# A change to a kernel

A Trainium2 kernel in Tile. Each change is traced through the code before it is run; then its result is given, and at the end why.

## The inputs

From the reference program:

~~~python
D_MODEL = 1024
BATCH = 1
SEQ = 1024
DEPTH = 1
CHUNK = 64
HEAD_DIM = 64
CONV_GROUPS = 8
CONV_DIM = CONV_GROUPS * HEAD_DIM
RWKV_HEADS = 8
RWKV_DIM = RWKV_HEADS * HEAD_DIM
MIX_DIM = CONV_DIM + RWKV_DIM
CONV_K = 3
DECAY_RANK = 64
ICLR_RANK = 64
GATE_RANK = 160
D_FF = 2816
RWKV_COLS = 3 * RWKV_DIM + DECAY_RANK + ICLR_RANK + GATE_RANK
IN_COLS = 3 * CONV_DIM + RWKV_COLS
RMS_EPS = 1e-6
GN_EPS = HEAD_DIM * 1e-5
PLE_DIM = 256
SWA_HEADS = 8
SWA_KV_HEADS = 2
SWA_GROUP = SWA_HEADS // SWA_KV_HEADS
WINDOW = 128
SWA_BLOCK = WINDOW
FOX_HEADS = 8
FOX_BLOCK = 128
D_FF_2 = 4 * D_MODEL
N_BRANCH = 2
SWA_Q = SWA_HEADS * HEAD_DIM
SWA_KV = SWA_KV_HEADS * HEAD_DIM
FOX_W = FOX_HEADS * HEAD_DIM
GATE_W = N_BRANCH * D_MODEL
SPLIT_POINTS = tuple(np.cumsum([SWA_Q, SWA_KV, SWA_KV, FOX_W, FOX_W, FOX_W, FOX_HEADS]).tolist())
D_IN = SPLIT_POINTS[-1] + GATE_W
_drawn_inputs = setup_inputs
def setup_inputs(seed=0):
    out = dict(first_inputs(seed))
    for name, value in second_inputs(seed + 1).items():
        if name != "x":
            out[name + "_2"] = value
    return out
def setup_inputs(seed=0):
    import zlib
    import numpy as np
    out = dict(_drawn_inputs(seed))
    spreads = {}
    factors = {'w2': 3.13,
     'a0': 3.302,
     'k_k': 5.714,
     'k_a': 5.447,
     'lnx_w': 5.952,
     'lnx_b': 8.0,
     'post_mix_g': 3.338,
     'pre_ffn_g': 3.315,
     'ffn_conv_b': 5.706,
     'post_ffn_g': 4.714,
     'g_mix_2': 8.0,
     'swa_sinks_2': 8.0,
     'g_mlp_2': 4.219,
     'g_ple_2': 8.0,
     'g_final_2': 2.878}
    for name, (base, spread) in spreads.items():
        noise = np.random.default_rng([zlib.crc32(name.encode()), seed]).standard_normal(out[name].shape)
        drawn = base * np.exp(spread * noise) if base else spread * noise
        out[name] = __import__('jax').numpy.asarray(drawn.astype(out[name].dtype))
    for name, factor in factors.items():
        out[name] = (out[name] * factor).astype(out[name].dtype)
    return out
~~~

## The kernel

This version passes the check below. Parts that the changes do not touch are left out, as marked.

~~~python
import math
from contextlib import ExitStack
import numpy as np
import concourse.bass as bass
import concourse.tile as tile
from concourse import mybir
from concourse.masks import make_identity
from concourse._compat import with_exitstack
F32 = mybir.dt.float32
F32R = mybir.dt.float32r
AF = mybir.ActivationFunctionType
ALU = mybir.AluOpType
AX = mybir.AxisListType
PSUM = bass.MemoryType.PSUM
D = 1024
NB = 8
H = 512
DC = math.exp(-0.5)
NEG = -1.0e30
CH1 = (5, 5, 4, 4, 4)
CH2 = (5, 5, 5, 5, 4, 4, 4)
BUFS = dict(am=2, q=10, t=49, tg=4, mt=1, pr=1, nm=1, hst=2, xs=2, hw=2, wc=3, cd=2, sm=12, m4=8, edge=16)
PBUFS = dict(mm=4, sp=1, sc=2, sy=1)
class VecMap:
    def __init__(self, table):
        self.n, self.at = 0, {}
        for name, cols in table:
            self.at[name] = self.n
            self.n += cols
VM = VecMap((
# ... lines 31 to 35 left out
class Tiles:
    def __init__(self, pool, bufs):
        self.pool, self.bufs = pool, bufs
    def __call__(self, tag, shape, dt=F32, name=None):
        return self.pool.tile(shape, dt, tag=tag, name=name or tag, bufs=self.bufs[tag])
class Kernel:
    def __init__(self, ctx, tc, vec):
        nc = self.nc = tc.nc
        e = ctx.enter_context
        c = self.const = e(tc.tile_pool(name="const", bufs=1))
        self.wp = e(tc.tile_pool(name="wp", bufs=2))
        self.tiny_pool = e(tc.tile_pool(name="tiny", bufs=2))
        self.a = Tiles(e(tc.tile_pool(name="act", bufs=1)), BUFS)
        self.p = Tiles(e(tc.tile_pool(name="psum", bufs=1, space=PSUM)), PBUFS)
        self.dp = e(tc.tile_pool(name="dram", bufs=1, space=bass.MemoryType.DRAM))
        self.vec = c.tile([128, VM.n], F32, name="vec")
        nc.sync.dma_start(out=self.vec, in_=vec)
        self.ident = c.tile([128, 128], F32, name="ident")
        make_identity(nc, self.ident)
        self.ones = c.tile([128, 128], F32R, name="ones_r")
        nc.vector.tensor_scalar(out=self.ones, in0=self.ident, scalar1=0.0, scalar2=1.0, op0=ALU.mult, op1=ALU.add)
    def t(self, name, dt=F32, tag="t"):
        return self.a(tag, [128, H], dt, name)
    def q(self, name, dt=F32, shape=(128, 1024)):
        return self.a("q", list(shape), dt, name)
    def ps(self, tag, shape=(128, H), name=None):
        return self.p(tag, list(shape), F32, name or "ps_" + tag)
    def pair(self, tag="t", name="pr"):
        if tag == "q":
            x = self.q(name + "q", F32R, (128, 2, H))
            return x[:, 0], x[:, 1]
        return self.t(name + "h", F32R), self.t(name + "l", F32R)
    def dram(self, name, blocks):
        return self.dp.tile([blocks, 128, 1024], F32, name=name)
    def vc(self, name, i):
        c = VM.at[name] + i
        return self.vec[:, c:c + 1]
    def load(self, src, hf, name="ld", tag="t"):
        x = self.t(name, tag=tag)
        self.nc.sync.dma_start(out=x, in_=src[:, hs(hf)])
        return x
    def split(self, src, pair):
        self.nc.scalar.copy(out=pair[0], in_=src)
        self.nc.vector.tensor_tensor(out=pair[1], in0=src, in1=pair[0], op=ALU.subtract)
    def load_w(self, wd, m, kb=8, cols=128):
        nc = self.nc
        raw = self.wp.tile([128, kb, cols], F32, tag="wr", name="wr")
        hi = self.wp.tile([128, kb, cols], F32R, tag="wh", name="wh")
        lo = self.wp.tile([128, kb, cols], F32R, tag="wl", name="wl")
        nc.sync.dma_start(out=raw, in_=wd[m])
        nc.scalar.copy(out=hi, in_=raw)
        nc.vector.tensor_tensor(out=lo, in0=raw, in1=hi, op=ALU.subtract)
        return hi, lo
    def mm3(self, w, x, hf, kb, cols=128, c0=0, n=H):
        ps = self.ps("mm")[:cols, :n]
        for j in range(kb):
            xh, xl = x[j][hf]
            for i, (a, b) in enumerate(((w[0], xh), (w[0], xl), (w[1], xh))):
                self.nc.tensor.matmul(
                    ps, lhsT=a[:, j, :cols], rhs=b[:, c0:c0 + n],
                    start=j == 0 and i == 0, stop=j == kb - 1 and i == 2)
        return ps
    def dense(self, wd, m, x, kb=8, halves=(0, 1), cols=128):
        w = self.load_w(wd, m, kb, cols)
        for hf in halves:
            yield hf, self.mm3(w, x, hf, kb, cols)
    def newton_rsqrt(self, v, q):
        nc = self.nc
        s, y, u = [self.tiny_pool.tile([128, 16], F32, tag=f"tiny{i}", name=f"tiny{i}")[:, :q] for i in range(1, 4)]
        nc.scalar.activation(out=s, in_=v, func=AF.Sqrt)
        nc.vector.reciprocal(y, s)
        nc.vector.tensor_tensor(out=u, in0=y, in1=y, op=ALU.mult)
        nc.vector.tensor_tensor(out=u, in0=u, in1=v, op=ALU.mult)
        nc.vector.tensor_scalar(out=u, in0=u, scalar1=-0.5, scalar2=1.5, op0=ALU.mult, op1=ALU.add)
        nc.vector.tensor_tensor(out=y, in0=y, in1=u, op=ALU.mult)
        return y
    def bcast_rsqrt(self, src, scale, add, op1=ALU.add, tag="t"):
        nc = self.nc
        n = src.shape[-1]
        q = n // 32
        r = self.t("rs", tag=tag)[:, :n]
        nc.vector.transpose(out=r, in_=src)
        v = self.tiny_pool.tile([128, 16], F32, tag="tiny0", name="tiny0")[:, :q]
        nc.vector.tensor_scalar(
            out=v, in0=r.rearrange("p (a b) -> p a b", b=32)[:, :, 0:1].rearrange("p a b -> p (a b)"),
            scalar1=scale, scalar2=add, op0=ALU.mult, op1=op1)
        y = self.newton_rsqrt(v, q)
        nc.vector.transpose(
            out=r.rearrange("p (a b) -> p a b", b=32),
            in_=y.rearrange("p (a b) -> p a b", b=1).to_broadcast([128, q, 32]))
        return r
    def part_sum(self, x, lhs, tag="t", ptag="sp"):
        n = x.shape[-1]
        pr = self.t("smh", F32R, tag)[:, :n], self.t("sml", F32R, tag)[:, :n]
        self.split(x, pr)
        ps = self.ps(ptag)[:, :n]
        self.nc.tensor.matmul(ps, lhsT=lhs, rhs=pr[0], start=True, stop=False)
        self.nc.tensor.matmul(ps, lhsT=lhs, rhs=pr[1], start=False, stop=True)
        return ps
    def rstd(self, srcs):
        nc = self.nc
        n = srcs[0].shape[-1]
        acc = None
        for s in srcs:
            sq = self.t("sq")[:, :n]
            nc.scalar.activation(out=sq, in_=s, func=AF.Square)
            if acc is not None:
                nc.vector.tensor_tensor(out=sq, in0=acc, in1=sq, op=ALU.add)
            acc = sq
        return self.bcast_rsqrt(self.part_sum(acc, self.ones), 1.0 / D, 1e-6)
    def norm_to(self, src, gname):
        nc = self.nc
        r = self.rstd(src)
        out = []
        for j in range(NB):
            x = self.t("xn")
            nc.vector.scalar_tensor_tensor(
                out=x, in0=src[j], scalar=self.vc(gname, j), in1=r, op0=ALU.mult, op1=ALU.mult)
            pr = self.pair(name="x")
            self.split(x, pr)
            out.append(pr)
        return out
    def norm_add(self, src, gname, res_d, hf):
        nc = self.nc
        r = self.rstd(src)
        for j in range(NB):
            x = self.load(res_d[j], hf, "res")
            nc.vector.scalar_tensor_tensor(
                out=src[j], in0=src[j], scalar=self.vc(gname, j), in1=r, op0=ALU.mult, op1=ALU.mult)
            nc.vector.tensor_tensor(out=src[j], in0=src[j], in1=x, op=ALU.add)
    def spill(self, src, dst, hf):
        for j in range(NB):
            self.nc.scalar.dma_start(out=dst[j][:, hs(hf)], in_=src[j])
    def load_pairs(self, srcs, hf, name="y"):
        out = []
        for s in srcs:
            x = self.load(s, hf)
            pr = self.pair(name=name)
            self.split(x, pr)
            out.append(pr)
        return out
def hs(hf):
    return slice(H * hf, H * hf + H)
def halves(x0, x1):
    return [list(p) for p in zip(x0, x1)]
def one(x, hf):
    return [{hf: p} for p in x]
class Mixer:
    def __init__(self, k, a, ya_d, yb_d):
        self.k, self.w, self.ya_d, self.yb_d = k, a, ya_d, yb_d
        nc = k.nc
        c = k.const
        self.d = {n: k.dram("d_" + n, 4) for n in ("sig", "aa", "g", "k", "r", "v")}
        self.d_l = k.dp.tile([8, 2, 16, 32, 32], F32, name="d_l")
        self.d_m = k.dp.tile([8, 2, 16, 8, 4, 32], F32, name="d_m")
        self.d_n = k.dp.tile([8, 4, 32, 32, 8], F32, name="d_n")
        self.hst = {}
        self.omu = c.tile([128, 15], F32, name="omu")
        self.oka = c.tile([128, 4], F32, name="oka")
        for t, n, name in ((self.omu, 15, "shift_mu"), (self.oka, 4, "k_a")):
            v = k.vec[:, VM.at[name]:VM.at[name] + n]
            nc.vector.tensor_scalar(out=t, in0=v, scalar1=-1.0, scalar2=1.0, op0=ALU.mult, op1=ALU.add)
        bo = k.t("bo")[:, 0:128]
        nc.vector.memset(bo, 0.0)
        nc.vector.memset(bo[0:64, 0:64], 1.0)
        nc.vector.memset(bo[64:128, 64:128], 1.0)
        self.bone = c.tile([128, 128], F32R, name="bone")
        nc.vector.tensor_copy(self.bone, bo)
        self.bavg = c.tile([128, 128], F32R, name="bavg")
        nc.vector.tensor_scalar(out=self.bavg, in0=bo, scalar1=1.0 / 64, scalar2=None, op0=ALU.mult)
        self.cmask = c.tile([128, H], F32, name="cmask")
        nc.vector.memset(self.cmask, 1.0)
        nc.vector.memset(self.cmask[:, 0:449:64], 0.0)
        self.amask = c.tile([128, 128], F32, name="amask")
        nc.gpsimd.memset(self.amask, 1.0)
        for p in (0, 64):
            for c0, base in ((0, -1), (64, 0)):
                blk = self.amask[p:p + 64, c0:c0 + 64]
                nc.gpsimd.affine_select(
                    out=blk, in_=blk, pattern=[[1, 64]], compare_op=ALU.is_ge, fill=0.0, base=base,
                    channel_multiplier=-1)
        self.minit = c.tile([128, 8, 32], F32, name="minit")
        nc.vector.memset(self.minit, 0.0)
        for r in range(4):
            nc.vector.memset(
                self.minit[32 * r:32 * r + 32].rearrange("p a b -> p (a b)")[:, r:r + 7 * 36 + 1:36], 1.0)
    def mix(self, blocks, mc, rows=128):
        k = self.k
        nc = k.nc
        prev = None
        mu = k.vc("shift_mu", mc)[:rows]
        for hf, ps in blocks:
            o = k.t("mix")
            nc.scalar.activation(out=o[:rows], in_=ps, func=AF.Copy, scale=self.omu[:rows, mc:mc + 1])
            nc.vector.scalar_tensor_tensor(
                out=o[:rows, 1:], in0=ps[:, :-1], scalar=mu, in1=o[:rows, 1:], op0=ALU.mult, op1=ALU.add)
            if prev is not None:
                nc.vector.scalar_tensor_tensor(
                    out=o[:rows, 0:1], in0=prev, scalar=mu, in1=o[:rows, 0:1], op0=ALU.mult, op1=ALU.add)
            else:
                prev = k.a("m4", [128, 1], name="edge")[:rows]
                nc.scalar.copy(out=prev, in_=ps[:, H - 1:H])
            yield hf, o
    def lora(self, xn):
        k, w = self.k, self.w
        nc = k.nc
        wa, g0, g1 = {}, {}, {}
        for hf, t in self.mix(k.dense(w["w_in1"], 24, xn), 12):
            nc.scalar.activation(out=t[0:64], in_=t[0:64], func=AF.Tanh)
            wa[hf] = t
        for hf, t in self.mix(k.dense(w["w_in1"], 25, xn), 13):
            nc.scalar.activation(out=t, in_=t, func=AF.Sigmoid)
            g0[hf] = t
        for hf, t in self.mix(k.dense(w["w_in1t"], 0, xn, cols=32), 14, rows=32):
            nc.scalar.activation(out=t[:32], in_=t[:32], func=AF.Sigmoid)
            g1[hf] = t
        ws = [k.t(n) for n in ("wa_w", "g2a_w", "g2b_w")]
        nc.sync.dma_start(out=ws[0], in_=w["w2a2"])
        nc.sync.dma_start(out=ws[1], in_=w["g2a"])
        nc.sync.dma_start(out=ws[2][:32], in_=w["g2b"])
        for hf in range(2):
            for j in range(4):
                js = slice(128 * j, 128 * j + 128)
                for kind, name in enumerate(("sig", "aa", "g")):
                    ps = k.ps("sp", name="psl")
                    o = k.t("lo")
                    if kind < 2:
                        r = slice(64 * kind, 64 * kind + 64)
                        nc.tensor.matmul(ps, lhsT=ws[0][r, js], rhs=wa[hf][r], start=True, stop=True)
                        nc.scalar.activation(out=o, in_=ps, func=AF.Sigmoid, bias=k.vc(("w0", "a0")[kind], j))
                    else:
                        nc.tensor.matmul(ps, lhsT=ws[1][:, js], rhs=g0[hf], start=True, stop=False)
                        nc.tensor.matmul(ps, lhsT=ws[2][:32, js], rhs=g1[hf][:32], start=False, stop=True)
                        nc.scalar.copy(out=o, in_=ps)
                    nc.scalar.dma_start(out=self.d[name][j][:, hs(hf)], in_=o)
    def krv(self, j, xn):
        for n, b in (("k", 1), ("r", 0), ("v", 2)):
            for hf, t in self.mix(self.k.dense(self.w["w_in1"], 12 + 4 * b + j, xn), 4 * b + j):
                self.k.nc.scalar.dma_start(out=self.d[n][j][:, hs(hf)], in_=t)
    def conv(self, j, xn):
        k, w = self.k, self.w["w_in1"]
        nc = k.nc
        z, o = k.q("cz"), k.q("co")
        for hf, ps in k.dense(w, j, xn):
            nc.scalar.copy(out=z[:, hs(hf)], in_=ps)
        for hf, ps in k.dense(w, 8 + j, xn):
            nc.vector.tensor_tensor(out=z[:, hs(hf)], in0=z[:, hs(hf)], in1=ps, op=ALU.mult)
        cw = lambda i: k.vc("conv_a_w", 4 * i + j)
        nc.scalar.activation(out=o, in_=z, func=AF.Copy, scale=cw(2))
        nc.vector.scalar_tensor_tensor(
            out=o[:, 1:], in0=z[:, :-1], scalar=cw(1), in1=o[:, 1:], op0=ALU.mult, op1=ALU.add)
        nc.vector.scalar_tensor_tensor(
            out=o[:, 2:], in0=z[:, :-2], scalar=cw(0), in1=o[:, 2:], op0=ALU.mult, op1=ALU.add)
        for hf, ps in k.dense(w, 4 + j, xn):
            nc.vector.tensor_tensor(out=o[:, hs(hf)], in0=o[:, hs(hf)], in1=ps, op=ALU.mult)
        nc.scalar.dma_start(out=self.ya_d[j], in_=o)
    def pre(self, u):
        k = self.k
        nc = k.nc
        j, hf = u
        ui = 2 * j + hf
        d = self.d
        ch = lambda ap: ap.rearrange("p (c t) -> p c t", t=64)
        sig = k.load(d["sig"][j], hf, "sig")
        kt = k.load(d["k"][j], hf, "kt")
        aa = k.load(d["aa"][j], hf, "aa")
        rt = k.load(d["r"][j], hf, "rt")
        vt = k.load(d["v"][j], hf, "vt")
        cum = k.t("cum")
        nc.vector.tensor_tensor_scan(
            out=cum, data0=self.cmask, data1=sig, initial=0.0, op0=ALU.mult, op1=ALU.add)
        W, Wi = k.t("W"), k.t("Wi")
        nc.scalar.activation(out=W, in_=cum, func=AF.Exp, scale=-DC)
        nc.scalar.activation(out=Wi, in_=cum, func=AF.Exp, scale=DC)
        wc = k.a("wc", [128, 8])
        nc.scalar.copy(out=wc, in_=W[:, 63:512:64])
        sq = k.t("sq")
        nc.scalar.activation(out=sq, in_=kt, func=AF.Square, scale=k.vc("k_k", j))
        rn = k.bcast_rsqrt(k.part_sum(sq, self.bone), 1.0, 1e-24, op1=ALU.max)
        kk = k.t("kk")
        nc.vector.scalar_tensor_tensor(out=kk, in0=kt, scalar=k.vc("k_k", j), in1=rn, op0=ALU.mult, op1=ALU.mult)
        ar = k.q("ar", shape=(128, 8, 2, 64))
        bk = k.q("bk", shape=(128, 8, 2, 64))
# ... lines 319 to 325 left out
        nc.scalar.activation(out=aa, in_=aa, func=AF.Identity, scale=k.vc("k_a", j), bias=self.oka[:, j:j + 1])
        nc.vector.tensor_tensor(out=aa, in0=aa, in1=kt, op=ALU.mult)
        nc.vector.tensor_tensor(out=bk[:, :, 1, :], in0=ch(aa), in1=ch(Wi), op=ALU.mult)
        am = k.a("am", [128, 8, 2, 128], name="am")
        for g in range(2):
            for p in range(2):
                q = slice(64 * p, 64 * p + 64)
                ps = k.ps("sp", (128, 4, 128), "psA")
# ... lines 334 to 344 left out
        lt = k.q("lt", shape=(128, 32, 32))
        for r in range(4):
            nc.sync.dma_start(out=lt[32 * r:32 * r + 32], in_=d_l.rearrange("b u i t -> (b u) i t"))
        nc.vector.scalar_tensor_tensor(
            out=aa, in0=rt, scalar=k.vc("r_k", j), in1=aa, op0=ALU.mult, op1=ALU.mult)
        bv = k.t("bv")
        nc.vector.tensor_tensor(out=bv, in0=k.part_sum(aa, self.bone), in1=vt, op=ALU.mult)
        bt = k.q("bt", shape=(128, 8, 128))
        uv = k.q("uv", shape=(128, 8, 128))
        nc.gpsimd.memset(uv[0:64], 0.0)
        for g in range(2):
            ps = k.ps("sp", (128, 4, 128), "psB")
# ... lines 357 to 359 left out
        ps = k.ps("sp", (128, 4, 128), "psV")
# ... lines 361 to 365 left out
        mt = k.a("mt", [128, 8, 32])
        nc.vector.tensor_copy(mt, self.minit)
        pr = k.a("pr", [128, 8, 32])
# ... lines 369 to 376 left out
        nm = k.a("nm", [128, 32, 8])
# ... lines 378 to 383 left out
    def chain(self, u, st):
        k = self.k
        nc = k.nc
        j, hf = u
        ar, am, bt, uv, wcs, bv, d_n = st
        amu = am.rearrange("p c h t -> p (c h) t")
        tr = k.a("t", [64, 16, 4, 8], name="tr")
        for r in range(4):
            nc.sync.dma_start(out=tr[0:32, :, r], in_=d_n[r, 0:16].rearrange("u t s -> t u s"))
        ps = k.ps("sc", (128, 16, 32), "psR")
# ... lines 394 to 397 left out
        nc.scalar.copy(out=tr[32:64].rearrange("p u r s -> p u (r s)"), in_=ps[32:64])
        ps = k.ps("sc", (128, 16, 32), "psT")
# ... lines 400 to 403 left out
        nc.scalar.copy(out=amu[0:32, :, 32:64], in_=ps[0:32])
        hst = k.a("hst", [128, 9, 64])
        if hf:
            nc.sync.dma_start(out=hst[:, 0], in_=self.hst[j])
        psy = k.ps("sy", (128, 8, 64), "psy")
        for c in range(8):
            first = hf == 0 and c == 0
            ps = k.ps("sc", (128, 64), "psX")
# ... lines 412 to 420 left out
            ps = k.ps("sc", (128, 128), "psU")
# ... lines 422 to 425 left out
            ps = k.ps("sc", (128, 64), "psH")
# ... lines 427 to 442 left out
        if not hf:
            self.hst[j] = k.dp.tile([128, 64], F32, name="d_h")
            nc.sync.dma_start(out=self.hst[j], in_=hst[:, 8])
        return psy, bv
    def post(self, u, psy, bv):
        k = self.k
        nc = k.nc
        j, hf = u
        y = k.t("y", tag="tg")
        nc.scalar.copy(out=y, in_=psy.rearrange("p c t -> p (c t)"))
        mean = k.part_sum(y, self.bavg, tag="tg", ptag="sy")
        nc.vector.tensor_tensor(out=y, in0=y, in1=mean, op=ALU.subtract)
        sq = k.t("ysq", tag="tg")
        nc.scalar.activation(out=sq, in_=y, func=AF.Square)
        rs = k.bcast_rsqrt(k.part_sum(sq, self.bavg, tag="tg", ptag="sy"), 1.0, 64e-5, tag="tg")
        nc.vector.scalar_tensor_tensor(out=y, in0=y, scalar=k.vc("lnx_w", j), in1=rs, op0=ALU.mult, op1=ALU.mult)
        nc.vector.scalar_tensor_tensor(out=y, in0=y, scalar=k.vc("lnx_b", j), in1=bv, op0=ALU.add, op1=ALU.add)
        gg = k.load(self.d["g"][j], hf, "gg", tag="tg")
        nc.vector.tensor_tensor(out=y, in0=y, in1=gg, op=ALU.mult)
        nc.scalar.dma_start(out=self.yb_d[j][:, hs(hf)], in_=y)
class GatedUp:
    def __init__(self, k, w, nff):
        self.k, self.w, self.nff = k, w, nff
        self.edge = {}
    def __call__(self, j, x, hvs):
# ... lines 468 to 470 left out
        for part in (0, 1):
            m = part * nff + j
            c = lambda i: k.vc("ffn_conv_w", i * 2 * nff + m)
            for hf, ps in k.dense(self.w, m, x, halves=hvs):
# ... lines 475 to 491 left out
                    ts[hf] = t
                else:
                    nc.vector.tensor_tensor(out=t, in0=ts[hf], in1=t, op=ALU.mult)
                    out[hf] = k.pair("tq"[1 - hf], "h")
                    k.split(t, out[hf])
        return out
class SquaredUp:
    def __init__(self, k, w):
        self.k, self.w = k, w
    def __call__(self, j, x, hvs):
        k = self.k
        out = {}
        for hf, ps in k.dense(self.w, j, x, halves=hvs):
            t = k.t("ft", tag="tg")
            k.nc.scalar.activation(out=t, in_=ps, func=AF.Relu)
            k.nc.vector.tensor_tensor(out=t, in0=t, in1=t, op=ALU.mult)
            out[hf] = k.pair("tq"[1 - hf], "h")
            k.split(t, out[hf])
        return out
class Ffn:
    def __init__(self, k, up, w_dn, chunks, seed=None):
        self.k, self.up, self.w_dn, self.chunks = k, up, w_dn, chunks
        self.acc = None
        self.seed = seed
        self.first = {}
    def begin(self, x, hf, js):
        for j in js:
            self.first.setdefault(j, {}).update(self.up(j, x, (hf,)))
    def alloc(self):
        k = self.k
        acc = []
# ... lines 523 to 532 left out
        self.acc = acc
    def down(self, ci, hid, hvs, fresh):
        k = self.k
        for m in range(NB):
            for hf, ps in k.dense(self.w_dn[ci], m, hid, kb=len(hid), halves=hvs):
                o = self.acc[m][:, hs(hf)]
                if fresh:
                    k.nc.scalar.copy(out=o, in_=ps)
                else:
                    k.nc.vector.tensor_tensor(out=o, in0=o, in1=ps, op=ALU.add)
# ... lines 543 to 558 left out
class Attention:
    def __init__(self, k, a, xn, sw_d, fx_d, gt_d):
        self.k, self.w, self.xn = k, a, xn
        self.sw_d, self.fx_d, self.gt_d = sw_d, fx_d, gt_d
        self.d_c = k.dp.tile([8, 1024], F32, name="d_c")
        nc = k.nc
        self.sinks = k.const.tile([128, 8], F32, name="sinks")
        nc.sync.dma_start(out=self.sinks, in_=a["sinks"][0:1, :].to_broadcast([128, 8]))
        self.cmsk = k.const.tile([128, 128], F32, name="cmsk")
        nc.gpsimd.memset(self.cmsk, 0.0)
        nc.gpsimd.affine_select(
            out=self.cmsk, in_=self.cmsk, pattern=[[-1, 128]], compare_op=ALU.is_ge, fill=NEG, base=0,
            channel_multiplier=1)
    def gate(self, m, hvs):
        k = self.k
        for hf, ps in k.dense(self.w["w_in2g"], m, self.xn, halves=hvs):
            g = k.t("gt")
            k.nc.scalar.activation(out=g, in_=ps, func=AF.Tanh, scale=0.5)
            k.nc.scalar.dma_start(out=self.gt_d[m][:, hs(hf)], in_=g)
# ... lines 578 to 581 left out
        for hf, ps in k.dense(self.w["w_in2f"], 0, self.xn, cols=8):
# ... lines 583 to 600 left out
        for hf, ps in k.dense(self.w["w_in2"], m, self.xn):
            v = k.t("v")
            nc.scalar.copy(out=v, in_=ps)
            pt = k.ps("sp", (128, 4, 128), "psv")
# ... lines 605 to 608 left out
    def queries(self, m):
        k = self.k
        nc = k.nc
        s = k.a("am", [128, 2, 1024], F32R, "qs")
        for hf, ps in k.dense(self.w["w_in2"], m, self.xn):
            for e in range(2):
                own, other = slice(64 * e, 64 * e + 64), slice(64 - 64 * e, 128 - 64 * e)
                nc.scalar.activation(out=s[own, e, hs(hf)], in_=ps[own], func=AF.Copy, scale=0.125)
                nc.vector.scalar_tensor_tensor(
                    out=s[other, e, hs(hf)], in0=ps[own], scalar=0.125, in1=s[own, e, hs(hf)],
                    op0=ALU.mult, op1=ALU.subtract)
        return s
# ... lines 621 to 625 left out
        for hf, ps in k.dense(self.w["w_in2"], m, self.xn):
# ... lines 627 to 634 left out
    def small(self, n=1):
        return self.k.a("sm", [128, n], name="sm")
# ... lines 637 to 651 left out
    def swa_block(self, kv, i, qs, kh, kl, v, bias):
        k = self.k
        nc = k.nc
        lo = max(0, i - 1) * 128
        n = (i + 1) * 128 - lo
        m, nm, sm, es = [self.small(4) for _ in range(4)]
        sc = k.q("S", shape=(128, 4, 256))
        for b in range(2):
            ps = k.ps("sc", (128, 2, 256), "pss")
# ... lines 661 to 680 left out
        return sc, lo, n
    def swa_pv(self, kv, i, v, sc, lo, n):
        k = self.k
        nc = k.nc
        po = k.ps("sy", (128, 2, 256), "pso")[0:64]
        nkb = n // 128
        for b in range(nkb):
            pt = k.ps("sp", (128, 4, 128), "pst")
# ... lines 689 to 700 left out
        nc.scalar.copy(out=y, in_=po)
# ... lines 702 to 705 left out
    def fox_bias(self, j):
        cs = []
        for e in range(2):
            c = self.k.q("cb")
            self.k.nc.sync.dma_start(out=c, in_=self.d_c[2 * j + e:2 * j + e + 1, :].to_broadcast([128, 1024]))
            cs.append(c)
        return cs
    def fox_scores(self, st, g):
        k = self.k
        nc = k.nc
        qs, kh, kl, cs = st
        out = {}
        for i in (2 * g, 2 * g + 1):
            rest = k.t("S2") if 4 <= i < 6 else None
            for e in range(2):
                own = slice(64 * e, 64 * e + 64)
                qc = slice(128 * i, 128 * i + 128)
# ... lines 723 to 726 left out
                for c0 in range(0, 128 * i + 128, H):
                    n = min(H, 128 * i + 128 - c0)
                    kc = slice(c0, c0 + n)
                    s = rest[:, 256 * e:256 * e + n] if c0 and rest is not None else k.t("S")[:, :n]
                    ps = k.ps("sc", name="pss")[:, :n]
                    nc.tensor.matmul(ps, lhsT=qs[:, e, qc], rhs=kh[e][:, kc], start=True, stop=False)
                    nc.tensor.matmul(ps, lhsT=qs[own, e, qc], rhs=kl[0][own, kc], start=False, stop=True)
# ... lines 734 to 756 left out
        return out
    def fox_pv(self, j, v, g, sc):
        k = self.k
        nc = k.nc
        po = k.ps("sy", (128, 2, 256), "pso")[0:64]
# ... lines 762 to 766 left out
                pt = k.ps("sp", (128, 4, 128), "pst")
# ... lines 768 to 781 left out
        nc.scalar.copy(out=y, in_=po)
# ... lines 783 to 786 left out
        def filler(n=1):
            for _ in range(n):
                if gates:
                    self.gate(*gates.pop(0))
# ... lines 791 to 826 left out
def branches(k, a, sw_d, fx_d, gt_d, res_d, h_d, hf):
# ... lines 828 to 839 left out
        pr = k.pair("q", "mx")
# ... lines 841 to 843 left out
        mixed.append(pr)
    src = []
    for m in range(NB):
        r = k.load(res_d[m], hf, "res")
        for _, ps in k.dense(a["w_mo"], m, one(mixed, hf), halves=(hf,)):
            nc.vector.tensor_tensor(out=r, in0=ps, in1=r, op=ALU.add)
        src.append(r)
    k.spill(src, h_d, hf)
    return src
def ple_proj(k, a, pj_d):
    p = halves(*[k.load_pairs([a["p"][0], a["p"][1]], hf, "p") for hf in range(2)])
    for m in range(NB):
        for hf, ps in k.dense(a["w_pp"], m, p, kb=2):
            o = k.t("pj")
            k.nc.scalar.copy(out=o, in_=ps)
            k.nc.scalar.dma_start(out=pj_d[m][:, hs(hf)], in_=o)
def ple(k, a, xn, hf, acc, pj_d, out, pieces):
    nc = k.nc
    for c0, n in pieces:
# ... lines 863 to 872 left out
        src = [acc[m][:, ts] for m in range(NB)]
# ... lines 874 to 880 left out
def tile_blocks(ctx, tc, a, out):
    k = Kernel(ctx, tc, a["vec"])
    nc = k.nc
    d = k.dram
    ya_d, yb_d, h_d, h2_d, h3_d = d("ya_d", 4), d("yb_d", 4), d("h_d", 8), d("h2_d", 8), d("h3_d", 8)
    sw_d, fx_d, gt_d, pj_d = d("sw_d", 4), d("fx_d", 4), d("gt_d", 16), d("pj_d", 8)
    norm_x = lambda hf: k.norm_to([k.load(a["x"][j], hf, "x") for j in range(NB)], "pre_mix_g")
    x0 = norm_x(0)
    ple_proj(k, a, pj_d)
    x1 = norm_x(1)
    xn = halves(x0, x1)
    mixer = Mixer(k, a, ya_d, yb_d)
    ff1 = Ffn(k, GatedUp(k, a["w_up"], 22), a["w_dn"], CH1)
    ff_in = [{} for _ in range(NB)]
    def w_out(hf):
        y = one(k.load_pairs([ya_d[j] for j in range(4)] + [yb_d[j] for j in range(4)], hf), hf)
        src = []
        for m in range(NB):
            for _, ps in k.dense(a["w_out"], m, y, halves=(hf,)):
                t = k.t("mx")
                nc.scalar.copy(out=t, in_=ps)
                src.append(t)
        return src
    def w_out_norm(src, hf):
        k.norm_add(src, "post_mix_g", a["x"], hf)
        k.spill(src, h_d, hf)
        for j, p in enumerate(k.norm_to(src, "pre_ffn_g")):
            ff_in[j][hf] = p
    hold = {}
    def w_out0():
        hold["src"] = w_out(0)
    steps = {
        1: [lambda: mixer.krv(2, xn)],
        2: [lambda: mixer.krv(3, xn)],
        3: [lambda: mixer.conv(0, xn)],
        4: [lambda: mixer.conv(1, xn)],
        5: [lambda: mixer.conv(2, xn), lambda: mixer.conv(3, xn)],
        6: [w_out0],
        7: [lambda: w_out_norm(hold["src"], 0), lambda: ff1.begin(ff_in, 0, range(0, 2))],
        8: [lambda: ff1.begin(ff_in, 0, range(2, CH1[0]))],
    }
    mixer.lora(xn)
    mixer.krv(0, xn)
    units = [(j, hf) for hf in range(2) for j in range(4)]
    st = mixer.pre(units[0])
    mixer.krv(1, xn)
    for i in range(1, 9):
        nxt = mixer.pre(units[i]) if i < 8 else None
        psy, bv = mixer.chain(units[i - 1], st)
        mixer.post(units[i - 1], psy, bv)
        st = nxt
        for f in steps[i]:
            f()
    w_out_norm(w_out(1), 1)
    ff1.begin(ff_in, 1, range(CH1[0]))
    at_in = [{} for _ in range(NB)]
    def finish1(hf, src):
        k.norm_add(src, "post_ffn_g", h_d, hf)
        k.spill(src, h2_d, hf)
        for j, p in enumerate(k.norm_to(src, "g_mix_2")):
            at_in[j][hf] = p
# ... lines 942 to 944 left out
    ff_in = [{} for _ in range(NB)]
    for hf in range(2):
        src = branches(k, a, sw_d, fx_d, gt_d, h2_d, h3_d, hf)
        for j, p in enumerate(k.norm_to(src, "g_mlp_2")):
            ff_in[j][hf] = p
    for hf in range(2):
        ff2.begin(ff_in, hf, range(CH2[0]))
    pl_in = [{} for _ in range(NB)]
    def finish2(hf, src):
        for j, p in enumerate(k.norm_to(src, "g_ple_2")):
            pl_in[j][hf] = p
    ff2.run(ff_in, finish2)
    ple(k, a, pl_in, 0, ff2.acc, pj_d, out, ((0, 512),))
    ple(k, a, pl_in, 1, ff2.acc, pj_d, out, ((0, 256), (256, 256)))
def _blocks(w, cols=128):
    kk, m = w.shape
    return np.ascontiguousarray(w.reshape(kk // 128, 128, m // cols, cols).transpose(2, 1, 0, 3))
def _feature_major(x):
    return np.ascontiguousarray(x.T).reshape(-1, 128, x.shape[0])
def _chunks(w, sizes):
    out, j = [], 0
    for n in sizes:
        out.append(_blocks(w[128 * j:128 * (j + n)]))
        j += n
    return out
def _vectors(inputs):
    v = np.zeros((128, VM.n), np.float32)
    for name, c in VM.at.items():
        x = np.asarray(inputs[name]).reshape(-1)
        n = -(-x.size // 128)
        b = np.zeros(n * 128, x.dtype)
        b[:x.size] = x
        v[:, c:c + n] = b.reshape(n, 128).T
    return v
# ... lines 979 to 1004 left out
def kernel(**inputs):
# ... lines 1006 to 1009 left out
    def dram(name, x):
        if isinstance(x, list):
            return [dram(f"{name}_{n}", y) for n, y in enumerate(x)]
        arrays[f"in_{name}"] = x
        return nc.dram_tensor(f"in_{name}", x.shape, mybir.dt.from_np(x.dtype), kind="ExternalInput").ap()
    a = {n: dram(n, x) for n, x in lay_out(inputs).items()}
    out = nc.dram_tensor("out_0", (8, 128, 1024), F32, kind="ExternalOutput").ap()
# ... lines 1017 to 1021 left out
~~~

## The check

Each version is built for the chip and then run in the instruction-level simulator with its race detector on. The run must end, and the outputs must be finite and agree with the reference within bounds. A version can fail by a data race, a semaphore race, a deadlock, NaN or inf, wrong values, a read of memory that it has not written, or a refusal by the build. The simulator fills memory that was never written with NaN and refuses most reads of bytes that still belong to an earlier tile. Tile gives a tile its slot at its first write; tiles of one tag take their slots in the order in which the code first writes them, while other ready work may be reordered; a deadlock over slots is found when the kernel is built.

## Change 1, to the kernel above

~~~diff
--- before.py
+++ after.py
@@ -19,8 +19,8 @@
 NEG = -1.0e30
 CH1 = (5, 5, 4, 4, 4)
 CH2 = (5, 5, 5, 5, 4, 4, 4)
-BUFS = dict(am=2, q=10, t=49, tg=4, mt=1, pr=1, nm=1, hst=2, xs=2, hw=2, wc=3, cd=2, sm=12, m4=8, edge=16)
-PBUFS = dict(mm=4, sp=1, sc=2, sy=1)
+BUFS = dict(am=2, q=10, t=35, tp=14, tg=4, tr=1, mt=1, pr=1, nm=1, hst=2, xs=2, hw=2, wc=4, cd=2, sm=10, m4=4, edge=12)
+PBUFS = dict(mm=3, sp=2, sc=2, sy=1)
 class VecMap:
     def __init__(self, table):
         self.n, self.at = 0, {}
@@ -99,9 +99,9 @@
         w = self.load_w(wd, m, kb, cols)
         for hf in halves:
             yield hf, self.mm3(w, x, hf, kb, cols)
-    def newton_rsqrt(self, v, q):
+    def newton_rsqrt(self, v, q, th):
         nc = self.nc
-        s, y, u = [self.tiny_pool.tile([128, 16], F32, tag=f"tiny{i}", name=f"tiny{i}")[:, :q] for i in range(1, 4)]
+        s, y, u = [self.tiny_pool.tile([128, 16], F32, tag=f"{th}{i}", name=f"tiny{i}")[:, :q] for i in range(1, 4)]
         nc.scalar.activation(out=s, in_=v, func=AF.Sqrt)
         nc.vector.reciprocal(y, s)
         nc.vector.tensor_tensor(out=u, in0=y, in1=y, op=ALU.mult)
@@ -115,11 +115,11 @@
         q = n // 32
         r = self.t("rs", tag=tag)[:, :n]
         nc.vector.transpose(out=r, in_=src)
-        v = self.tiny_pool.tile([128, 16], F32, tag="tiny0", name="tiny0")[:, :q]
+        v = self.tiny_pool.tile([128, 16], F32, tag=tag + "0", name="tiny0")[:, :q]
         nc.vector.tensor_scalar(
             out=v, in0=r.rearrange("p (a b) -> p a b", b=32)[:, :, 0:1].rearrange("p a b -> p (a b)"),
             scalar1=scale, scalar2=add, op0=ALU.mult, op1=op1)
-        y = self.newton_rsqrt(v, q)
+        y = self.newton_rsqrt(v, q, tag)
         nc.vector.transpose(
             out=r.rearrange("p (a b) -> p a b", b=32),
             in_=y.rearrange("p (a b) -> p a b", b=1).to_broadcast([128, q, 32]))
@@ -142,7 +142,7 @@
             if acc is not None:
                 nc.vector.tensor_tensor(out=sq, in0=acc, in1=sq, op=ALU.add)
             acc = sq
-        return self.bcast_rsqrt(self.part_sum(acc, self.ones), 1.0 / D, 1e-6)
+        return self.bcast_rsqrt(self.part_sum(acc, self.ones, ptag="mm"), 1.0 / D, 1e-6)
     def norm_to(self, src, gname):
         nc = self.nc
         r = self.rstd(src)
@@ -166,11 +166,11 @@
     def spill(self, src, dst, hf):
         for j in range(NB):
             self.nc.scalar.dma_start(out=dst[j][:, hs(hf)], in_=src[j])
-    def load_pairs(self, srcs, hf, name="y"):
+    def load_pairs(self, srcs, hf, name="y", tag="t"):
         out = []
         for s in srcs:
             x = self.load(s, hf)
-            pr = self.pair(name=name)
+            pr = self.pair(tag, name)
             self.split(x, pr)
             out.append(pr)
         return out
@@ -219,13 +219,13 @@
         for r in range(4):
             nc.vector.memset(
                 self.minit[32 * r:32 * r + 32].rearrange("p a b -> p (a b)")[:, r:r + 7 * 36 + 1:36], 1.0)
-    def mix(self, blocks, mc, rows=128):
+    def mix(self, blocks, mc, rows=128, tag="t"):
         k = self.k
         nc = k.nc
         prev = None
         mu = k.vc("shift_mu", mc)[:rows]
         for hf, ps in blocks:
-            o = k.t("mix")
+            o = k.t("mix", tag=tag)
             nc.scalar.activation(out=o[:rows], in_=ps, func=AF.Copy, scale=self.omu[:rows, mc:mc + 1])
             nc.vector.scalar_tensor_tensor(
                 out=o[:rows, 1:], in0=ps[:, :-1], scalar=mu, in1=o[:rows, 1:], op0=ALU.mult, op1=ALU.add)
@@ -236,38 +236,42 @@
                 prev = k.a("m4", [128, 1], name="edge")[:rows]
                 nc.scalar.copy(out=prev, in_=ps[:, H - 1:H])
             yield hf, o
-    def lora(self, xn):
-        k, w = self.k, self.w
-        nc = k.nc
-        wa, g0, g1 = {}, {}, {}
-        for hf, t in self.mix(k.dense(w["w_in1"], 24, xn), 12):
-            nc.scalar.activation(out=t[0:64], in_=t[0:64], func=AF.Tanh)
-            wa[hf] = t
-        for hf, t in self.mix(k.dense(w["w_in1"], 25, xn), 13):
-            nc.scalar.activation(out=t, in_=t, func=AF.Sigmoid)
-            g0[hf] = t
-        for hf, t in self.mix(k.dense(w["w_in1t"], 0, xn, cols=32), 14, rows=32):
-            nc.scalar.activation(out=t[:32], in_=t[:32], func=AF.Sigmoid)
-            g1[hf] = t
-        ws = [k.t(n) for n in ("wa_w", "g2a_w", "g2b_w")]
-        nc.sync.dma_start(out=ws[0], in_=w["w2a2"])
-        nc.sync.dma_start(out=ws[1], in_=w["g2a"])
-        nc.sync.dma_start(out=ws[2][:32], in_=w["g2b"])
-        for hf in range(2):
+    def low_rank(self, j, hf, name, terms, func, bias=None):
+        k = self.k
+        nc = k.nc
+        ps = k.ps("sp", name="psl")
+        for i, (w, x) in enumerate(terms):
+            nc.tensor.matmul(ps, lhsT=w[:, 128 * j:128 * j + 128], rhs=x, start=i == 0, stop=i == len(terms) - 1)
+        o = k.t("lo")
+        if bias is not None:
+            nc.scalar.activation(out=o, in_=ps, func=func, bias=k.vc(bias, j))
+        else:
+            nc.scalar.copy(out=o, in_=ps)
+        nc.scalar.dma_start(out=self.d[name][j][:, hs(hf)], in_=o)
+    def decay_rate(self, xn):
+        k = self.k
+        nc = k.nc
+        w = k.t("wa_w", tag="tp")
+        nc.sync.dma_start(out=w, in_=self.w["w2a2"])
+        for hf, x in self.mix(k.dense(self.w["w_in1"], 24, xn), 12):
+            nc.scalar.activation(out=x[0:64], in_=x[0:64], func=AF.Tanh)
             for j in range(4):
-                js = slice(128 * j, 128 * j + 128)
-                for kind, name in enumerate(("sig", "aa", "g")):
-                    ps = k.ps("sp", name="psl")
-                    o = k.t("lo")
-                    if kind < 2:
-                        r = slice(64 * kind, 64 * kind + 64)
-                        nc.tensor.matmul(ps, lhsT=ws[0][r, js], rhs=wa[hf][r], start=True, stop=True)
-                        nc.scalar.activation(out=o, in_=ps, func=AF.Sigmoid, bias=k.vc(("w0", "a0")[kind], j))
-                    else:
-                        nc.tensor.matmul(ps, lhsT=ws[1][:, js], rhs=g0[hf], start=True, stop=False)
-                        nc.tensor.matmul(ps, lhsT=ws[2][:32, js], rhs=g1[hf][:32], start=False, stop=True)
-                        nc.scalar.copy(out=o, in_=ps)
-                    nc.scalar.dma_start(out=self.d[name][j][:, hs(hf)], in_=o)
+                self.low_rank(j, hf, "sig", [(w[0:64], x[0:64])], AF.Sigmoid, "w0")
+                self.low_rank(j, hf, "aa", [(w[64:128], x[64:128])], AF.Sigmoid, "a0")
+    def gate(self, xn):
+        k = self.k
+        nc = k.nc
+        w = [k.t(n, tag="tg") for n in ("g2a_w", "g2b_w")]
+        nc.sync.dma_start(out=w[0], in_=self.w["g2a"])
+        nc.sync.dma_start(out=w[1][:32], in_=self.w["g2b"])
+        g0 = {}
+        for hf, x in self.mix(k.dense(self.w["w_in1"], 25, xn), 13, tag="tg"):
+            nc.scalar.activation(out=x, in_=x, func=AF.Sigmoid)
+            g0[hf] = x
+        for hf, x in self.mix(k.dense(self.w["w_in1t"], 0, xn, cols=32), 14, rows=32):
+            nc.scalar.activation(out=x[:32], in_=x[:32], func=AF.Sigmoid)
+            for j in range(4):
+                self.low_rank(j, hf, "g", [(w[0], g0[hf]), (w[1][:32], x[:32])], None)
     def krv(self, j, xn):
         for n, b in (("k", 1), ("r", 0), ("v", 2)):
             for hf, t in self.mix(self.k.dense(self.w["w_in1"], 12 + 4 * b + j, xn), 4 * b + j):
@@ -275,44 +279,46 @@
     def conv(self, j, xn):
         k, w = self.k, self.w["w_in1"]
         nc = k.nc
-        z, o = k.q("cz"), k.q("co")
+        z, o = [k.t("cz") for _ in range(2)], [k.t("co") for _ in range(2)]
+        cw = lambda i: k.vc("conv_a_w", 4 * i + j)
         for hf, ps in k.dense(w, j, xn):
-            nc.scalar.copy(out=z[:, hs(hf)], in_=ps)
+            nc.scalar.copy(out=z[hf], in_=ps)
         for hf, ps in k.dense(w, 8 + j, xn):
-            nc.vector.tensor_tensor(out=z[:, hs(hf)], in0=z[:, hs(hf)], in1=ps, op=ALU.mult)
-        cw = lambda i: k.vc("conv_a_w", 4 * i + j)
-        nc.scalar.activation(out=o, in_=z, func=AF.Copy, scale=cw(2))
-        nc.vector.scalar_tensor_tensor(
-            out=o[:, 1:], in0=z[:, :-1], scalar=cw(1), in1=o[:, 1:], op0=ALU.mult, op1=ALU.add)
-        nc.vector.scalar_tensor_tensor(
-            out=o[:, 2:], in0=z[:, :-2], scalar=cw(0), in1=o[:, 2:], op0=ALU.mult, op1=ALU.add)
+            nc.vector.tensor_tensor(out=z[hf], in0=z[hf], in1=ps, op=ALU.mult)
+            nc.scalar.activation(out=o[hf], in_=z[hf], func=AF.Copy, scale=cw(2))
+            for i in (1, 2):
+                nc.vector.scalar_tensor_tensor(
+                    out=o[hf][:, i:], in0=z[hf][:, :-i], scalar=cw(2 - i), in1=o[hf][:, i:], op0=ALU.mult, op1=ALU.add)
+                if hf:
+                    nc.vector.scalar_tensor_tensor(
+                        out=o[1][:, :i], in0=z[0][:, H - i:], scalar=cw(2 - i), in1=o[1][:, :i],
+                        op0=ALU.mult, op1=ALU.add)
         for hf, ps in k.dense(w, 4 + j, xn):
-            nc.vector.tensor_tensor(out=o[:, hs(hf)], in0=o[:, hs(hf)], in1=ps, op=ALU.mult)
-        nc.scalar.dma_start(out=self.ya_d[j], in_=o)
+            nc.vector.tensor_tensor(out=o[hf], in0=o[hf], in1=ps, op=ALU.mult)
+            nc.scalar.dma_start(out=self.ya_d[j][:, hs(hf)], in_=o[hf])
     def pre(self, u):
         k = self.k
         nc = k.nc
         j, hf = u
-        ui = 2 * j + hf
         d = self.d
         ch = lambda ap: ap.rearrange("p (c t) -> p c t", t=64)
-        sig = k.load(d["sig"][j], hf, "sig")
-        kt = k.load(d["k"][j], hf, "kt")
-        aa = k.load(d["aa"][j], hf, "aa")
-        rt = k.load(d["r"][j], hf, "rt")
-        vt = k.load(d["v"][j], hf, "vt")
-        cum = k.t("cum")
+        sig = k.load(d["sig"][j], hf, "sig", "tp")
+        kt = k.load(d["k"][j], hf, "kt", "tp")
+        aa = k.load(d["aa"][j], hf, "aa", "tp")
+        rt = k.load(d["r"][j], hf, "rt", "tp")
+        vt = k.load(d["v"][j], hf, "vt", "tp")
+        cum = k.t("cum", tag="tp")
         nc.vector.tensor_tensor_scan(
             out=cum, data0=self.cmask, data1=sig, initial=0.0, op0=ALU.mult, op1=ALU.add)
-        W, Wi = k.t("W"), k.t("Wi")
+        W, Wi = k.t("W", tag="tp"), k.t("Wi", tag="tp")
         nc.scalar.activation(out=W, in_=cum, func=AF.Exp, scale=-DC)
         nc.scalar.activation(out=Wi, in_=cum, func=AF.Exp, scale=DC)
         wc = k.a("wc", [128, 8])
         nc.scalar.copy(out=wc, in_=W[:, 63:512:64])
-        sq = k.t("sq")
+        sq = k.t("sq", tag="tp")
         nc.scalar.activation(out=sq, in_=kt, func=AF.Square, scale=k.vc("k_k", j))
-        rn = k.bcast_rsqrt(k.part_sum(sq, self.bone), 1.0, 1e-24, op1=ALU.max)
-        kk = k.t("kk")
+        rn = k.bcast_rsqrt(k.part_sum(sq, self.bone, tag="tp"), 1.0, 1e-24, op1=ALU.max, tag="tp")
+        kk = k.t("kk", tag="tp")
         nc.vector.scalar_tensor_tensor(out=kk, in0=kt, scalar=k.vc("k_k", j), in1=rn, op0=ALU.mult, op1=ALU.mult)
         ar = k.q("ar", shape=(128, 8, 2, 64))
         bk = k.q("bk", shape=(128, 8, 2, 64))
@@ -326,6 +332,16 @@
         nc.scalar.activation(out=aa, in_=aa, func=AF.Identity, scale=k.vc("k_a", j), bias=self.oka[:, j:j + 1])
         nc.vector.tensor_tensor(out=aa, in0=aa, in1=kt, op=ALU.mult)
         nc.vector.tensor_tensor(out=bk[:, :, 1, :], in0=ch(aa), in1=ch(Wi), op=ALU.mult)
+        nc.vector.scalar_tensor_tensor(
+            out=aa, in0=rt, scalar=k.vc("r_k", j), in1=aa, op0=ALU.mult, op1=ALU.mult)
+        bv = k.t("bv", tag="tp")
+        nc.vector.tensor_tensor(out=bv, in0=k.part_sum(aa, self.bone, tag="tp"), in1=vt, op=ALU.mult)
+        return u, ar, bk, vt, wc, bv
+    def solve(self, st):
+        k = self.k
+        nc = k.nc
+        (j, hf), ar, bk, vt, wc, bv = st
+        ui = 2 * j + hf
         am = k.a("am", [128, 8, 2, 128], name="am")
         for g in range(2):
             for p in range(2):
@@ -345,10 +361,6 @@
         lt = k.q("lt", shape=(128, 32, 32))
         for r in range(4):
             nc.sync.dma_start(out=lt[32 * r:32 * r + 32], in_=d_l.rearrange("b u i t -> (b u) i t"))
-        nc.vector.scalar_tensor_tensor(
-            out=aa, in0=rt, scalar=k.vc("r_k", j), in1=aa, op0=ALU.mult, op1=ALU.mult)
-        bv = k.t("bv")
-        nc.vector.tensor_tensor(out=bv, in0=k.part_sum(aa, self.bone), in1=vt, op=ALU.mult)
         bt = k.q("bt", shape=(128, 8, 128))
         uv = k.q("uv", shape=(128, 8, 128))
         nc.gpsimd.memset(uv[0:64], 0.0)
@@ -387,7 +399,7 @@
         j, hf = u
         ar, am, bt, uv, wcs, bv, d_n = st
         amu = am.rearrange("p c h t -> p (c h) t")
-        tr = k.a("t", [64, 16, 4, 8], name="tr")
+        tr = k.a("tr", [64, 16, 4, 8])
         for r in range(4):
             nc.sync.dma_start(out=tr[0:32, :, r], in_=d_n[r, 0:16].rearrange("u t s -> t u s"))
         ps = k.ps("sc", (128, 16, 32), "psR")
@@ -492,7 +504,7 @@
                     ts[hf] = t
                 else:
                     nc.vector.tensor_tensor(out=t, in0=ts[hf], in1=t, op=ALU.mult)
-                    out[hf] = k.pair("tq"[1 - hf], "h")
+                    out[hf] = k.pair(("q", "tp")[hf], "h")
                     k.split(t, out[hf])
         return out
 class SquaredUp:
@@ -505,7 +517,7 @@
             t = k.t("ft", tag="tg")
             k.nc.scalar.activation(out=t, in_=ps, func=AF.Relu)
             k.nc.vector.tensor_tensor(out=t, in0=t, in1=t, op=ALU.mult)
-            out[hf] = k.pair("tq"[1 - hf], "h")
+            out[hf] = k.pair(("q", "tp")[hf], "h")
             k.split(t, out[hf])
         return out
 class Ffn:
@@ -716,7 +728,7 @@
         qs, kh, kl, cs = st
         out = {}
         for i in (2 * g, 2 * g + 1):
-            rest = k.t("S2") if 4 <= i < 6 else None
+            rest = k.t("S2", tag="tp") if 4 <= i < 6 else None
             for e in range(2):
                 own = slice(64 * e, 64 * e + 64)
                 qc = slice(128 * i, 128 * i + 128)
@@ -727,7 +739,7 @@
                 for c0 in range(0, 128 * i + 128, H):
                     n = min(H, 128 * i + 128 - c0)
                     kc = slice(c0, c0 + n)
-                    s = rest[:, 256 * e:256 * e + n] if c0 and rest is not None else k.t("S")[:, :n]
+                    s = rest[:, 256 * e:256 * e + n] if c0 and rest is not None else k.t("S", tag="tp")[:, :n]
                     ps = k.ps("sc", name="pss")[:, :n]
                     nc.tensor.matmul(ps, lhsT=qs[:, e, qc], rhs=kh[e][:, kc], start=True, stop=False)
                     nc.tensor.matmul(ps, lhsT=qs[own, e, qc], rhs=kl[0][own, kc], start=False, stop=True)
@@ -844,14 +856,14 @@
         mixed.append(pr)
     src = []
     for m in range(NB):
-        r = k.load(res_d[m], hf, "res")
+        r = k.load(res_d[m], hf, "res", "tp")
         for _, ps in k.dense(a["w_mo"], m, one(mixed, hf), halves=(hf,)):
             nc.vector.tensor_tensor(out=r, in0=ps, in1=r, op=ALU.add)
         src.append(r)
     k.spill(src, h_d, hf)
     return src
 def ple_proj(k, a, pj_d):
-    p = halves(*[k.load_pairs([a["p"][0], a["p"][1]], hf, "p") for hf in range(2)])
+    p = halves(*[k.load_pairs([a["p"][0], a["p"][1]], hf, "p", "q") for hf in range(2)])
     for m in range(NB):
         for hf, ps in k.dense(a["w_pp"], m, p, kb=2):
             o = k.t("pj")
@@ -884,7 +896,7 @@
     d = k.dram
     ya_d, yb_d, h_d, h2_d, h3_d = d("ya_d", 4), d("yb_d", 4), d("h_d", 8), d("h2_d", 8), d("h3_d", 8)
     sw_d, fx_d, gt_d, pj_d = d("sw_d", 4), d("fx_d", 4), d("gt_d", 16), d("pj_d", 8)
-    norm_x = lambda hf: k.norm_to([k.load(a["x"][j], hf, "x") for j in range(NB)], "pre_mix_g")
+    norm_x = lambda hf: k.norm_to([k.load(a["x"][j], hf, "x", "tp") for j in range(NB)], "pre_mix_g")
     x0 = norm_x(0)
     ple_proj(k, a, pj_d)
     x1 = norm_x(1)
@@ -897,7 +909,7 @@
         src = []
         for m in range(NB):
             for _, ps in k.dense(a["w_out"], m, y, halves=(hf,)):
-                t = k.t("mx")
+                t = k.t("mx", tag=("t", "tp")[hf])
                 nc.scalar.copy(out=t, in_=ps)
                 src.append(t)
         return src
@@ -909,27 +921,33 @@
     hold = {}
     def w_out0():
         hold["src"] = w_out(0)
-    steps = {
-        1: [lambda: mixer.krv(2, xn)],
-        2: [lambda: mixer.krv(3, xn)],
-        3: [lambda: mixer.conv(0, xn)],
-        4: [lambda: mixer.conv(1, xn)],
-        5: [lambda: mixer.conv(2, xn), lambda: mixer.conv(3, xn)],
-        6: [w_out0],
-        7: [lambda: w_out_norm(hold["src"], 0), lambda: ff1.begin(ff_in, 0, range(0, 2))],
-        8: [lambda: ff1.begin(ff_in, 0, range(2, CH1[0]))],
+    fill = {
+        0: [lambda: mixer.krv(3, xn)],
+        1: [lambda: mixer.conv(0, xn)],
+        2: [lambda: mixer.conv(1, xn)],
+        3: [lambda: mixer.conv(2, xn)],
+        4: [lambda: mixer.conv(3, xn)],
+        5: [w_out0],
+        6: [lambda: w_out_norm(hold["src"], 0), lambda: ff1.begin(ff_in, 0, range(0, 2))],
+        7: [lambda: ff1.begin(ff_in, 0, range(2, CH1[0]))],
     }
-    mixer.lora(xn)
+    units = [(j, hf) for hf in range(2) for j in range(4)]
     mixer.krv(0, xn)
-    units = [(j, hf) for hf in range(2) for j in range(4)]
-    st = mixer.pre(units[0])
+    mixer.decay_rate(xn)
+    pre = mixer.pre(units[0])
     mixer.krv(1, xn)
-    for i in range(1, 9):
-        nxt = mixer.pre(units[i]) if i < 8 else None
-        psy, bv = mixer.chain(units[i - 1], st)
-        mixer.post(units[i - 1], psy, bv)
-        st = nxt
-        for f in steps[i]:
+    st = mixer.solve(pre)
+    pre = mixer.pre(units[1])
+    mixer.krv(2, xn)
+    mixer.gate(xn)
+    for i in range(8):
+        psy, bv = mixer.chain(units[i], st)
+        if i < 7:
+            st = mixer.solve(pre)
+        mixer.post(units[i], psy, bv)
+        if i < 6:
+            pre = mixer.pre(units[i + 2])
+        for f in fill[i]:
             f()
     w_out_norm(w_out(1), 1)
     ff1.begin(ff_in, 1, range(CH1[0]))
~~~

### Trace

1. The diff, in order.
- BUFS: t 49 to 35, new tp=14 and tr=1, wc 4, sm 10, m4 4, edge 12. PBUFS: mm=3, sp=2, sc=2, sy=1.
- newton_rsqrt and bcast_rsqrt: tiny tags are named after the caller's tag.
- rstd: its sum goes to PSUM tag mm. load_pairs and mix take a tag.
- lora becomes low_rank, decay_rate (wa_w in tp) and gate (weights and g0 in tg).
- conv: four 512-wide t tiles replace two q tiles.
- pre: its tiles go to tp, bv moves up, and the second part becomes solve. tr leaves t.
- GatedUp and SquaredUp: half-1 pairs go to tp. fox S and S2, branches' residual, norm_x loads and w_out(1) go to tp. ple_proj pairs go to q.
- The main loop is re-pipelined.

2. PSUM. 3+2+2+1 = 8 slots of one 2 KiB bank each, and the Trainium skill's PSUM page gives 8 banks per partition. It fits. The rstd sum in mm is start/stop bracketed and read by one transpose, so it releases its slot.

3. t while xn is held. xn is 8 blocks × 2 halves × 2 = 32 tiles. During norm_x(1) the peak is 32 pairs + r + xn = 34 of 35. The acc/sq/smh/sml tiles come when only 16 are held. It fits.

4. conv in the remaining 3 slots. z[0], z[1], o[0], o[1] make 36. Does o[1] wait for ever? Its first write is `activation(out=o[hf], in_=z[hf]` at hf=1. z[0] cannot be released, because `in0=z[0][:, H - i:]` accumulates into o[1]. z[1] is its source. o[0], however, is complete after the hf=0 trip. Its remaining users are the hf=0 trip of the last loop, `out=o[hf], in0=o[hf], in1=ps`, and its store. These need weights and an mm bank, not o[1], and no new t tile is first written between. The weight tags have 2 slots, and the preceding mm results are consumed by the z multiply without o[1]. Ready work may be ordered ahead of the slot wait, so o[0] is stored and o[1] takes its slot: 32+3 = 35 exactly. No cycle, though with no margin.

5. conv values. Shift i=1 uses cw(1) and z[0][:, 511:] into o[1][:, :1]. Shift i=2 uses cw(0) and z[0][:, 510:] into o[1][:, :2]. The previous full-width form used cw(1) with `:-1` and cw(0) with `:-2`. z[0] was multiplied on the earlier trip. Both halves of ya_d[j] are stored. Values are the same.

6. decay_rate and gate. decay_rate holds x and one o in t, within 3. low_rank with w[0:64], x[0:64] and w[64:128], x[64:128] repeats the old partition ranges and biases w0, a0. gate sums w[0] with g0 and w[1][:32] with x[:32], start on the first and stop on the last. Its tg tiles are two weights and g0[0], g0[1], exactly 4, and no post tile comes before they are finished. It closes.

7. tp in pre. First trip: wa_w is finished with decay_rate. At pre(units[i+2]), solve(i+1) has used vt and post(i) has used bv(i), so only bv(i+1) is older. Counting sig, kt, aa, rt, vt, cum, W, Wi, sq, smh, sml, rs, kk gives 13 even without releases, and with the old bv 14. Later smh, sml and bv reuse sig, cum, sq and others whose readers precede them. Hidden lines between may use more, but none is shown.

8. Order of data. pre(units[0]) follows krv(0) and decay_rate. units[1] needs krv(1), issued. At i=0 units[2] needs krv(2), issued; at i=1 units[3] needs krv(3), from fill[0]; units[4] to [7] reuse those j. gate precedes the first post, which reads d["g"]. w_out0 in fill[5] needs ya_d from conv(3), fill[4], and half 0 of yb_d from posts 0 to 3. chain(4) reads self.hst[0] created in chain(0). All producers precede.

9. chain/solve overlap. psy keeps the only sy bank until post(i) copies it. Solve(i+1) between them shows only sp allocations. am=2 covers am(i) and am(i+1). wc: unit i's is finished, i+1 and i+2 are live, under 4. q: ar, bt, uv of i+1 and ar, bk of i+2 make 5; solve adds lt, bt, uv after chain's are readable to their end. Under 10. post in tg: y, ysq, smh, sml are 4, and rs follows the split sources' release.

10. Does solve lack a name? It unpacks j, hf, ar, bk, vt, wc, bv and defines ui. The aa and rt lines moved with bv. aa is overwritten only after its bk product has read it, the same order as before. Some of its other lines are left out.

11. w_out and ff1. w_out(0): xn is past its last use; 16 y tiles, one load and 8 mx are 25. w_out(1): 16 ff_in + 16 y + 1 load = 33, with mx as 8 in tp. w_out_norm(.., 1): 32 + r + xn = 34. ff1.begin half 0 puts 5 pairs in q; half 1 puts 10 tiles in tp after src's 8 are finished. Persistent edges for 5 blocks × 2 parts are at most 10 if one per block, under 12; the allocation is left out.

12. Attention. fox_scores group 3 has 2 blocks × 2 heads × 2 pieces = 8 S tiles; group 2 has 2 × (2 S + 1 S2) = 6. Both groups alive are 14, exactly tp. branches then holds 8 in tp. In ple_proj, p takes 4 q tiles. small(4) takes 4 of 10 sm per swa block; other holders are left out, as are alloc, run and ple.

13. tiny tags. v and s, y, u share the caller's prefix inside their own pool, with two slots each; v is read in newton_rsqrt before its release. No clash with act's tags, which are another pool.

14. Space. t plus tp stays 49 tiles. tr adds 16·4·8·4 = 2048 bytes, and eight new tiny tags of 2 × 64 bytes add 1024, against small cuts in sm, m4 and edge. The growth is near 3 KiB, and the total cannot be formed because xs, hw, cd and the vec columns are left out.

15. Weighing. No certain fault follows. The riskiest new access is o[1] in conv at the 36th t tile, closed by the hf=0 trip of `tensor_tensor(out=o[hf], in0=o[hf], in1=ps` and its store, which free o[0]. Remaining risk is slot pressure in unseen lines, a deadlock at build, then space. The forecast is a pass.

Verdict before the run: it passes the check (chance of passing: 75 in 100).

### Result

The version deadlocked.

~~~text
DeadlockException: Deadlock detected!
Tile hl_7577 (needed by I-7579, InstTensorTensor from kernel.py::79) is waiting for a slot of tag 't' of pool 'act' (bufs=35); all of that tag's slots are held by hh_7496, hh_7576, hl_7497, xh_6232, xh_6238, xh_6244, xh_6250, xh_6256, xh_6262, xh_6268, xh_6274, xh_7374, xh_7380, xh_7386, xh_7392, xh_7398, xh_7404, xh_7410, xh_7416, xl_6233, xl_6239, xl_6245, xl_6251, xl_6257, xl_6263, xl_6269, xl_6275, xl_7375, xl_7381, xl_7387, xl_7393, xl_7399, xl_7405, xl_7411, xl_7417.
Tile ft_7809 (needed by I-7810, InstActivation from kernel.py::488) is waiting for a slot of tag 'tg' of pool 'act' (bufs=4); all of that tag's slots are held by ft_7569, ft_7649, ft_7729, ft_7771.
Tile wh_7907 (needed by I-7910, InstTensorCopy from kernel.py::86) is waiting for a slot of tag 'wh' (without tag= or offset=, a tile's tag is its name) of pool 'wp' (bufs=2); all of that tag's slots are held by wh_7827, wh_7867.
Tile wr_7986 (needed by I-7989, InstDMACopy from kernel.py::85) is waiting for a slot of tag 'wr' (without tag= or offset=, a tile's tag is its name) of pool 'wp' (bufs=2); all of that tag's slots are held by wr_7906, wr_7946.
If the tiles on a line above must be live at the same time, raise bufs= for their tag or give some of them another tag.
  line 1035, in kernel: with tile.TileContext(nc) as tc:
~~~

## Trying a fix

The t line shows 35 held tiles: 8 xh and 8 xl of each half make 32, and hh_7496, hl_7497 and hh_7576 are three h tiles. hl_7577 would be the 36th. Change 1 calls `k.pair(("q", "tp")[hf], "h")`, but `pair` tests only for "q" and otherwise calls `self.t` without a tag, so half-1 pairs land in t. Step 11 wrongly put them in tp. `ff1.begin(ff_in, 1, range(CH1[0]))` needs 5 × 2 = 10 such tiles beside 32 inputs: 42, which the old t=49 held. Later up blocks still need the inputs, and the pairs wait for down. The tg, wh and wr lines are likely the backlog behind this. `pair` must pass its tag on; that mends `GatedUp` and `SquaredUp` together.

~~~diff
--- before.py
+++ after.py
@@ -65,5 +65,5 @@
             x = self.q(name + "q", F32R, (128, 2, H))
             return x[:, 0], x[:, 1]
-        return self.t(name + "h", F32R), self.t(name + "l", F32R)
+        return self.t(name + "h", F32R, tag), self.t(name + "l", F32R, tag)
     def dram(self, name, blocks):
         return self.dp.tile([blocks, 128, 1024], F32, name=name)
~~~

The half-1 pairs of a five-block chunk take 10 of 14 tp slots once w_out(1)'s 8 mx tiles are spent, and t keeps its 32 inputs plus 3. Callers with the default tag are unchanged, and no pool grows. The second up, with 10 more tiles, must reuse the first chunk's slots, as it had to with the old 17 spare. The risk is a slot wait in left-out attention, run or ple lines, now limited to 3 spare t tiles. A pass is likelier. Chance of passing: 73 in 100.

The patched version passed the check.

The run shows that the 14 slots of `tp` suffice with the ten half-1 tiles in them, and that no left-out line hid a second fault for this check; the patched version was not run on a chip. The patch cures the fault, for the half-1 pairs adds no waits beyond those on the slots of `tp`, the tag that the change chose, and gives up no part of the change. What the forecast says of the "second up" rests on the left-out `run`, so it is a guess.

## Why change 1 failed

A tile's tag is the one that reaches `self.pool.tile` in `Tiles`, not the one that a caller names, and a tag with more tiles that must be live at the same time than it has slots stops the build. Before the change the untagged `return` in `pair` was harmless for the hidden pairs: `GatedUp` and `SquaredUp` asked for "t" or "q", so the default was the tag meant, and the larger `t` had room for the inputs and the hidden pairs together.

On a chip. The build stops while the instructions are being ordered, so no program exists and nothing reaches a chip.

The trace in hindsight. Step 11 failed: "half 1 puts 10 tiles in tp". Step 1 had already stated "half-1 pairs go to tp" as a fact. The caller's argument was taken as the tile's tag, and the body of `pair`, printed and untouched by the diff, was not followed to its last line.

Step 11 counted the 32 inputs in `t` for `w_out_norm`, but made no sum of `t` for `ff1.begin` of half 1, where the ten hidden tiles come on top of them.

Step 15 placed the remaining risk in unseen lines, although this fault stands in printed ones. It ranked `o[1]` in `conv` as the riskiest tile; the message does not name it, and the patched version keeps that code and passes. The arithmetic of step 14 (2048 + 1024 bytes) recounts correctly.

To carry over. When a change passes a new tag through a helper, follow the branch that the call takes down to the pool call, then count the tiles under the tag that actually arrives there.
